# A change to a kernel

A Trainium2 kernel in raw Bass. Each change is traced through the code before it is run; then its result is given, and at the end why.

## The inputs

From the reference program:

~~~python
D_MODEL = 1024
BATCH = 1
SEQ = 256
DEPTH = 2
N_MIXERS = 4
D_FF = 2816
N_MOD = 9
EPS = 1e-6
Q_BLOCK = 128
GRID_W = 64
POOL_WINDOWS = (2, 4, 8, 16)
N_POOL = len(POOL_WINDOWS)
POOL_GROUP = D_MODEL // N_POOL
DIFF_HEADS = 8
DIFF_HEAD_DIM = D_MODEL // DIFF_HEADS // 2
DIFF_V_DIM = 2 * DIFF_HEAD_DIM
ROPE_THETA = 500000.0
ROT_DIM = DIFF_HEAD_DIM // 4
GQA_HEADS = 8
GQA_KV_HEADS = 2
GQA_HEAD_DIM = D_MODEL // GQA_HEADS
GQA_GROUP = GQA_HEADS // GQA_KV_HEADS
GQA_Q_DIM = GQA_HEADS * GQA_HEAD_DIM
GQA_KV_DIM = GQA_KV_HEADS * GQA_HEAD_DIM
AXIAL_THETA = 10000.0
AXIAL_DIM = GQA_HEAD_DIM // 2
CONV_WIDTH = 3
DEPTH_2 = 1
A_HEADS = 8
A_HEAD_DIM = 64
A_WIDTH = A_HEADS * A_HEAD_DIM
MOBA_BLOCK = 256
MOBA_TOPK = 3
MOBA_QCHUNK = 32
ROPE_THETA_2 = 10000.0
B_HEADS = 4
B_HEAD_DIM = 128
B_WIDTH = B_HEADS * B_HEAD_DIM
MLSTM_CHUNK = 64
CONV_WIDTH_2 = 4
D_FF_2 = ((8 * D_MODEL + 3 * 256 - 1) // (3 * 256)) * 256
NORM_EPS = 1e-6
IN_WIDTH = sum(IN_SIZES)
def setup_inputs(seed=0):
    out = dict(first_inputs(seed))
    for name, value in second_inputs(seed + 1).items():
        if name != "x":
            out[name + "_2"] = value
    return out
def setup_inputs(seed=0):
    import zlib
    import numpy as np
    out = dict(_drawn_inputs(seed))
    spreads = {}
    factors = {'norm_mix_g_2': 5.071,
     'b_igate_2': 200.0,
     'mlstm_norm_g_2': 23.625,
     'norm_ffn_g_2': 11.063,
     'norm_final_g_2': 21.585}
    for name, (base, spread) in spreads.items():
        noise = np.random.default_rng([zlib.crc32(name.encode()), seed]).standard_normal(out[name].shape)
        drawn = base * np.exp(spread * noise) if base else spread * noise
        out[name] = __import__('jax').numpy.asarray(drawn.astype(out[name].dtype))
    for name, factor in factors.items():
        out[name] = (out[name] * factor).astype(out[name].dtype)
    return out
~~~

## The kernel

This version passes the check below. Parts that the changes do not touch are left out, as marked.

~~~python
import math
from collections import namedtuple
from contextlib import ExitStack
import numpy as np
import concourse.bass as bass
from concourse import mybir
F32 = mybir.dt.float32
F32R = mybir.dt.float32r
ALU = mybir.AluOpType
ACT = mybir.ActivationFunctionType
AX = mybir.AxisListType
P = 128
D = 1024
S = 256
TB = S // P
KT = D // P
# ... lines 17 to 26 left out
A, B, T, M = 4, 5, 6, 7
# ... lines 28 to 37 left out
    def __init__(self, first, i=None, per=0):
        self.first, self.i, self.per = first, i, per
        self.at = first if i is None else i * per + first
# ... lines 41 to 48 left out
    def next(self, name):
        n = self.n.get(name, 0)
        self.n[name] = n + 1
        if self.i is None:
            return Nth(n)
        return Nth(n, self.i, self.per[name])
    def seen(self, name):
        n = self.n.get(name, 0)
        return n if self.i is None else self.i * self.per[name] + n
# ... lines 58 to 99 left out
def build(nc, d, out):
    ctx = ExitStack()
    def sb(name, cols, dt=F32, parts=P):
        return ctx.enter_context(nc.sbuf_tensor(name, [parts, cols], dt))
    def sem(name):
        return ctx.enter_context(nc.semaphore(name))
    with ctx:
        ps = ctx.enter_context(nc.psum_tensor("ps", [P, 8, BLK], F32))
        raw = sb("raw", RAW * PIECE)
        whi = sb("whi", RING * PIECE, F32R)
        wlo = sb("wlo", RING * PIECE, F32R)
        xres = sb("xres", TB * D)
        nthi = sb("nthi", KT * S, F32R)
        ntlo = sb("ntlo", KT * S, F32R)
        xn = sb("xn", TB * D)
        gate = sb("gate", D)
        hthi = sb("hthi", 2 * 2 * S, F32R)
        htlo = sb("htlo", 2 * 2 * S, F32R)
        arena = sb("arena", 9984)
        ident = sb("ident", P)
        ones = sb("ones", P)
        cols = sb("cols", 120)
        modb = sb("modb", 2 * NMOD * KT)
        modc = sb("modc", 2 * NMOD * KT)
        scol = sb("scol", KT)
        warm = sb("warm", 2)
        cact = sb("cact", KT)
        ss = sb("ss", 2)
        ssg = sb("ssg", 2)
        rstd = sb("rstd", 2)
        rboth = sb("rboth", 2)
# ... lines 131 to 136 stand in the diff
        ntl = ntlo[:, :].rearrange("p (k s) -> p k s", k=KT)
        hth = hthi[:, :].rearrange("p (b k s) -> p b k s", b=2, k=2)
        htl = htlo[:, :].rearrange("p (b k s) -> p b k s", b=2, k=2)
        C_NORM, C_C, C_MIX, C_FFN, C_CONV, C_POOL, C_FINAL = 0, 48, 56, 64, 72, 104, 112
# ... lines 141 to 157 left out
        def halves(buf, at):
            return [buf[:, at + 4 * MCH * i:at + 4 * MCH * (i + 1)].rearrange("p (k n) -> p k n", k=4) for i in range(2)]
        mbuf = [mraw, halves(arena, 5120)]
        mfirst = [mraw, mraw, halves(arena, 5504), halves(arena, 5504)]
# ... lines 162 to 164 left out
        row = arena[:, 9984 - D:9984]
        ar = Arena()
        ar.at = 4 * MCH * 2 + MCH + TB * FFW
# ... lines 168 to 171 left out
        qkv = ar.take(TB * 3 * D).rearrange("p (t n) -> p t n", t=TB)
# ... lines 173 to 205 left out
        ar.at = rest
# ... lines 207 to 210 left out
        hb = xn[:, 0:D].rearrange("p (h t n) -> p h t n", h=HB, t=TB)
# ... lines 212 to 222 left out
        filled = {b: sem(f"filled{b}") for b in (A, B, T, M)}
        xt_done, xn_dve, xn_act = sem("xt_done"), sem("xn_dve"), sem("xn_act")
        drained = {b: sem(f"drained{b}") for b in (A, B, T, M)}
# ... lines 226 to 235 left out
        gate_used, csum_done = sem("gate_used"), sem("csum_done")
# ... lines 237 to 241 left out
        cols_copied = sem("cols_copied")
        row_landed, band_landed, attn_landed, mix_landed, late_landed = (
            sem("row_landed"), sem("band_landed"), sem("attn_landed"), sem("mix_landed"), sem("late_landed"))
# ... lines 245 to 250 stand in the diff
            sem("pcols_ready"), sem("pcol_ready"), sem("shift_landed"), sem("shift_ready"))
        band_v, band_s = sem("band_v"), sem("band_s")
        lam_prod, lam_exp = sem("lam_prod"), sem("lam_exp")
# ... lines 254 to 259 left out
        gated, gab_ready, pick_landed = sem("gated"), sem("gab_ready"), sem("pick_landed")
# ... lines 261 to 271 left out
        MOD_HEAD = [(0, 4), (0, 16), (1, 14), None, None]
        MOD_STEP = [((0, 5), (0, 6)), ((0, 17),), ((1, 7),), ((1, 16),), ()]
        MOD_LOOP = [(0, 7), (1, 0), (1, 8), None, None]
        MOD_TURN = [None, None, None, (1, 17), None]
# ... lines 276 to 278 left out
        TURNS = 3
# ... lines 280 to 287 left out
        START = {"ffn0": 0, "pool": 33, "ffn1": 34, "ffn2": 67, "qkv": 100, "wo": 112, "ffn3": 116, "in": 149,
# ... lines 289 to 314 left out
        def broadcast(row, n):
            return row.rearrange("(a n) -> a n", a=1).to_broadcast([P, n])
        @block.sync
        def _(sp):
# ... lines 319 to 380 left out
            sp.dma_start(ident[:, :], d["ident"]).then_inc(ident_landed, 16)
# ... lines 382 to 406 left out
            sp.dma_start(out[0, P:2 * P, BLK:D], xnt[:, 1, BLK:D]).then_inc(out_done, 16)
# ... lines 408 to 411 left out
        def _(pe):
# ... lines 413 to 418 left out
            def bank(b):
                f = n.next(b)
                if f.first:
                    pe.wait_ge(drained[b], f.at)
                return ps[:, b, :]
# ... lines 424 to 427 left out
            def turned(t, h, first):
# ... lines 429 to 458 left out
            def down_block(w, par, t, start, stop, halves=(0, 1)):
                wh, wl = w
                for h in halves:
                    for k in range(2):
                        mm = three(ps[:, 2 * t + h, :], hth[:, par, k, t * P:(t + 1) * P],
                                   htl[:, par, k, t * P:(t + 1) * P], wh[:, k, h, :], wl[:, k, h, :],
                                   start and k == 0, stop and k == 1)
                return mm
# ... lines 467 to 485 left out
            def turn_inner():
# ... lines 487 to 489 left out
                for k in range(2):
                    for t in range(TB):
                        mm = pe.transpose(o[:, (2 * k + t) * P:(2 * k + t + 1) * P],
                                          sil[:, t, k * P:(k + 1) * P], ident[:, :])
                mm.then_inc(filled[T], 1)
            def turn_one(j, b, into=T):
                pe.wait_ge(drained[b], n.seen(b))
                o = bank(into)
                for k in range(2):
                    mm = pe.transpose(o[:, k * P:(k + 1) * P], sil[:, j, k * P:(k + 1) * P], ident[:, :])
# ... lines 500 to 507 left out
            def turn_chunk():
# ... lines 509 to 511 left out
                for q in range(MCH // P):
                    mm = pe.transpose(o[:, q * P:(q + 1) * P], acc[:, q * P:(q + 1) * P], ident[:, :])
# ... lines 514 to 523 left out
                mm.then_inc(filled[M], 1)
            def turn_row(kept):
                o = bank(M)
# ... lines 527 to 535 stand in the diff
                    mm = pe.transpose(o[:, q * P:(q + 1) * P], cols_[:, 4 * h + q:4 * h + q + 1].to_broadcast([P, P]), ident[:, :])
                mm.then_inc(filled[b], 1)
            def turn_join(blocks=(0, 1)):
                for t in blocks:
                    j = n.next("join").at
                    if j < TB:
                        pe.wait_ge(rdiag_ready, j + 1)
                    for h in range(2):
                        if j >= TB:
                            pe.wait_ge(xs_ready, 2 * (j - TB) + h + 1)
                        for q in range(4):
                            o, c = ps[:, 2 * t + h, q * P:(q + 1) * P], slice((4 * h + q) * P, (4 * h + q + 1) * P)
                            if j >= TB:
                                mm = pe.transpose(o, xnt[:, t, c], ident[:, :])
# ... lines 550 to 552 left out
            def keep_awake(b, count):
                pe.wait_ge(drained[b], n.seen(b))
                for _ in range(count):
                    pe.transpose(ps[:, b, 0:P], ident[:, :], ident[:, :])
            def turn_half(src, t, h):
                b = TURNED[t][h]
                o = bank(b)
                for q in range(4):
                    mm = pe.transpose(o[:, q * P:(q + 1) * P], src[:, t, (4 * h + q) * P:(4 * h + q + 1) * P], ident[:, :])
                mm.then_inc(filled[b], 1)
            def ffn_head(f):
                first, s = n.next("turned").at, n.next("sums").at
                w0, w1 = [], []
                o = bank(A)
                for h in range(2):
                    w0.append(views())
                    turned(0, h, first)
# ... lines 570 to 596 left out
                down_block(d0, 0, 1, True, False).then_inc(w_used, 1)
# ... lines 598 to 600 left out
            def first_head():
# ... lines 602 to 640 left out
                down_block(d0, 0, 1, True, False).then_inc(w_used, 1)
            def ffn_steps(f):
                def step(par, between=None, middle=None, behind=None):
# ... lines 644 to 646 left out
                    down_block(w, 1 - par, 0, False, False)
                    if middle:
                        middle()
                    down_block(w, 1 - par, 1, False, False).then_inc(w_used, 1)
# ... lines 651 to 653 left out
                step(0, middle=turn_chunk if len(MOD_STEP[f]) == 2 else None,
                     behind=turn_chunk if MOD_STEP[f] and not MOD_LOOP[f] else None)
                c = 2 if MOD_LOOP[f] else 0
                turns = TURNS - bool(MOD_TURN[f])
                with pe.Fori(0, turns) as i:
                    n.enter(i, {"piece": 6, A: 2, B: 2, T: 2, **({M: c, "chunk": c} if c else {})})
                    for e in range(2):
                        step(1 - e, turn_chunk if MOD_LOOP[f] else None)
                    n.leave(turns)
                if MOD_TURN[f]:
                    step(1, behind=turn_chunk)
                    step(0)
            def ffn(f, gated):
# ... lines 667 to 671 left out
                ffn_steps(f)
                columns(turn_chunk if MOD_LOOP[f] else None)
                d8 = down_piece()
# ... lines 675 to 680 stand in the diff
                    w.append(views())
                    mm = block_half(o, 0, h, w[h])
# ... lines 683 to 701 stand in the diff
                o = bank(B)
                for h in range(2):
                    block_half(o, 1, h, w[h]).then_inc(w_used, 1)
                if f in (1, 2, 3):
                    turn_join((0,))
                down_block(d9, 1, 1, False, False, halves=(0,))
                turn_one(1, B)
                down_block(d9, 1, 1, False, False, halves=(1,)).then_inc(w_used, 1)
                pe.wait_ge(drained[T], n.seen(T))
                if f == 4:
                    down_block(d10, 0, 1, False, True, halves=(0,)).then_inc(last_half, 1)
                    down_block(d10, 0, 1, False, True, halves=(1,)).then_inc(w_used, 1)
                else:
                    down_block(d10, 0, 1, False, True).then_inc(w_used, 1)
            def pool():
                o = [bank(A), bank(B), bank(T), ps[:, 1, :]]
                for t in range(TB):
# ... lines 719 to 725 left out
                    if t == 0:
                        sum_chunk()
                        pe.wait_ge(pcol_ready, 1)
                        gate_row(pcol, 0, M)
                gate_row(pcol, 1, M)
# ... lines 731 to 879 left out
            def second_mix():
# ... lines 881 to 908 left out
                def turn_gates():
                    pe.wait_ge(gated, 1)
# ... lines 911 to 1080 left out
            pe.transpose(o[:, 256:328], brow[1][:, :], ident[0:72, 0:72]).then_inc(filled[A], 1)
# ... lines 1082 to 1099 left out
        def _(act):
            n = Tally()
            own = Chain(act, act_chain)
            def make_hi():
# ... lines 1104 to 1108 left out
                nc.scalar.activation(whi[:, s * PIECE:(s + 1) * PIECE], raw[:, r * PIECE:(r + 1) * PIECE],
                                     ACT.Copy).then_inc(w_hi, 1)
# ... lines 1111 to 1113 left out
            def pass_by(*banks):
                for b in banks:
                    n.next(b)
                    if b in (A, B):
                        n.next(f"filled {b}")
            def full(b):
                pass_by(b)
                act.wait_ge(filled[b], n.seen(f"filled {b}" if b in (A, B) else b))
                return ps[:, b, :]
# ... lines 1123 to 1135 left out
            def inner_hi(par):
                o = full(T)
                nc.scalar.activation(hthi[:, par * BLK:(par + 1) * BLK], o, ACT.Copy).then_inc(ht_hi, 1)
# ... lines 1139 to 1146 left out
            def gate_row(h, b, scale):
                o = full(b)
                nc.scalar.activation(gate[:, h * BLK:(h + 1) * BLK], o, ACT.Copy, scale=scale).then_inc(drained[b], 1)
# ... lines 1150 to 1164 left out
            def x_hi(t, j):
                for h in range(2):
                    act.wait_ge((xn_dve, xn_act)[h], 2 * j + t + 1)
                    nc.scalar.activation(nth[:, 4 * h:4 * h + 4, t * P:(t + 1) * P],
                                         xnt[:, t, h * BLK:(h + 1) * BLK].rearrange("p (k s) -> p k s", k=4),
                                         ACT.Copy).then_inc(nt_hi, 1)
            def gained_squares(t):
# ... lines 1172 to 1174 left out
                nc.scalar.activation(junk, xnt[:, t, :], ACT.Square, scale=D ** -0.5, accum_out=ssg[:, t:t + 1]).then_inc(zq_done, 1)
            def scaled_rows(t, two_norms=False):
# ... lines 1177 to 1182 left out
                for h in range(2):
                    c = slice(h * BLK, (h + 1) * BLK)
                    nc.scalar.activation(xnt[:, t, c], x[:, t, c], ACT.Copy, scale=r[:, t:t + 1]).then_inc(xs_ready, 1)
            def join(g_cols, shift, splits, tail=None, silu_at=None, gated=False):
                j = n.next("join").at
                squares(0)
                ahead = min(splits[0], 1)
                split(ahead)
                scaled_rows(0)
                split(splits[0] - ahead)
                if tail is not None:
                    gated_half(1, full_at(B, tail + 1))
                    second_half(0, j, g_cols, shift)
                    one_hi(0, 1)
                    x_hi(0, j)
                    split(splits[1])
                else:
                    split(splits[1])
                    second_half(0, j, g_cols, shift)
                    x_hi(0, j)
                split(splits[2])
                if silu_at is not None:
                    nc.scalar.activation(warm[:, silu_at:silu_at + 1], ident[:, 0:1], ACT.Silu)
                squares(1)
                split(splits[3])
                if gated:
                    gated_half(0, full(A))
                scaled_rows(1)
                return j
# ... lines 1212 to 1247 left out
            def scaled_tiles(k0, j):
                act.wait_ge(g_ready, j)
                g_cols, shift = scol, mod_cols(0, 0)
# ... lines 1251 to 1254 left out
            def half_hi(t, h):
                act.wait_ge((xn_dve, xn_act)[t], h + 1)
                nc.scalar.activation(nth[:, 4 * h:4 * h + 4, t * P:(t + 1) * P],
                                     xnt[:, t, h * BLK:(h + 1) * BLK].rearrange("p (k s) -> p k s", k=4), ACT.Copy).then_inc(nt_hi, 1)
# ... lines 1259 to 1298 left out
            def turned_half_hi(t, h, b):
                o = full(b)
                nc.scalar.activation(nth[:, 4 * h:4 * h + 4, t * P:(t + 1) * P],
                                     o.rearrange("p (k s) -> p k s", k=4), ACT.Copy).then_inc(nt_hi, 1)
# ... lines 1303 to 1308 left out
            def keep_row(dst):
                o = full(M)
                nc.scalar.activation(dst, o[0:1, :], ACT.Copy).then_inc(drained[M], 1)
                n.next(M)
            def ffn_steps(f):
                step(0, 0)
                skip_chunk(MOD_HEAD[f])
                for c in MOD_STEP[f]:
                    skip_chunk(c)
                c = 2 if MOD_LOOP[f] else 0
                turns = TURNS - bool(MOD_TURN[f])
                with act.Fori(0, turns) as i:
                    n.enter(i, {"piece": 6, A: 2, B: 2, T: 2, f"filled {A}": 2, **({M: c} if c else {})})
                    for e in range(2):
                        step(1 - e)
                        skip_chunk(MOD_LOOP[f])
                    n.leave(turns)
                if MOD_TURN[f]:
                    step(1)
                    skip_chunk(MOD_TURN[f])
                    step(0)
            def ffn(f, j, cols_, gated):
                if f == 0:
                    first_head()
                else:
                    ffn_head(f, j, *cols_)
                ffn_steps(f)
                split(3)
# ... lines 1337 to 1356 stand in the diff
                    act.wait_ge(pcols_ready, 1)
                    for k in range(KT):
                        nc.scalar.activation(mixed[:, k, :], mixed[:, k, :], ACT.Copy, scale=mod_cols(0, 3)[:, k:k + 1])\
                          .then_inc(shift_ready, 1)
                return START[f"ffn{f}"] + 29
            def scaled_band(t):
                act.wait_ge(rstd_done, TB + t + 1)
                nc.scalar.activation(band[:, 2:4, t, :], band[:, 2:4, t, :], ACT.Copy, scale=rstd[:, t:t + 1]).then_inc(band_s, 1)
            def pool():
                squares(0)
                split(2)
                gated_half(1, full_at(B, START["ffn0"] + 30))
# ... lines 1369 to 1374 left out
                pass_by(A, B, T)
                row = n.next("gate")
                act.wait_ge(gate_used, 2 * row.at)
                for g in range(4):
                    if g % 2 == 0:
                        gate_row(g // 2, M, 1.0)
                    act.wait_ge(pool_mixed, 2 * g + 2)
                    nc.scalar.activation(nth[:, 2 * g:2 * g + 2, :], mixed[:, 2 * g:2 * g + 2, :], ACT.Copy)\
                      .then_inc(pool_hi, 1)
                split(1)
            def diff_attention(j, g_cols, shift):
                def keep(b, t, o):
                    nc.scalar.activation(pair_of(t, 0), o.rearrange("p (g n) -> p g n", g=2), ACT.Copy).then_inc(drained[A], 1)
                def block(b):
                    act.wait_ge(qkv_full, b + 1)
                    o = ps[:, (b + 1) % 2, :]
                    if b < 3:
                        e = nc.scalar.activation(pair_of(0, b + 1), o.rearrange("p (g n) -> p g n", g=2), ACT.Copy)
# ... lines 1393 to 1395 left out
                def turned_qk(h):
                    o = full(T)
                    nc.scalar.activation(qkT[:, h % 2, 0:S], o[:, 0:S], ACT.Copy, scale=HD1 ** -0.5)
                    nc.scalar.activation(qkT[:, h % 2, S:2 * S], o[:, S:2 * S], ACT.Copy).then_inc(drained[T], 1)
# ... lines 1400 to 1411 left out
                def weights(h):
                    o = full(T)
                    if h == 4:
                        act.wait_ge(gate_used, 2 * n.seen("gate"))
                    nc.scalar.activation(avT_of[h].rearrange("p t k q -> p (t k q)"), o, ACT.Copy).then_inc(drained[T], 1)
# ... lines 1417 to 1429 left out
                for h in range(7):
# ... lines 1431 to 1438 left out
                    if h == 6:
                        for t in range(TB):
                            act.wait_ge(early_turned, t + 1)
                            nc.scalar.activation(nth[:, 0:4, t * P:(t + 1) * P],
                                                 ps[:, 2 * t + 1, :].rearrange("p (k s) -> p k s", k=4),
                                                 ACT.Copy).then_inc(nt_hi, 1)
# ... lines 1445 to 1456 left out
                act.wait_ge(gate_used, 2 * row.at)
# ... lines 1458 to 1460 left out
            def second_mix(j, g_cols):
                def keep(b, t, o):
                    nc.scalar.activation(convin[:, b, t, :], o, ACT.Copy).then_inc(drained[A], 1)
# ... lines 1464 to 1477 left out
                def others(b, dst, func=ACT.Copy):
                    act.wait_ge(w_used, START["in"] + 2 * b + 7)
# ... lines 1480 to 1504 left out
                nc.scalar.activation(r1, r1, ACT.Exp, scale=-1.0).then_inc(rows_done, 1)
# ... lines 1506 to 1508 left out
                def decays(h):
                    pass_by(T, A)
                    act.wait_ge(decay_in, h + 1)
                    nc.scalar.activation(decay, decay, ACT.Exp, scale=-1.0).then_inc(decay_out, 1)
# ... lines 1513 to 1524 left out
                def turned_pair():
                    o = full(T)
                    nc.scalar.activation(qTa, o[:, 0:S], ACT.Copy, scale=HDA ** -0.5)
                    nc.scalar.activation(kTa, o[:, S:2 * S], ACT.Copy).then_inc(drained[T], 1)
# ... lines 1529 to 1543 left out
                for h in range(HA + 1):
# ... lines 1545 to 1549 left out
                    if h:
# ... lines 1551 to 1565 left out
                        nc.scalar.activation(paT, o[:, 0:3 * P], ACT.Copy).then_inc(drained[M], 1)
# ... lines 1567 to 1591 left out
            norm = scol, mod_cols(0, 0)
# ... lines 1593 to 1599 left out
            norm = scol, mod_cols(0, 6)
            j = join(*norm, (0, 0, 0, 1))
            at = ffn(1, j, norm, True)
            norm = scol, mod_cols(1, 0)
            j = join(*norm, (2, 1, 1, 0), tail=at)
            at = ffn(2, j, norm, True)
            norm = scol, mod_cols(1, 3)
            j = join(*norm, (2, 1, 1, 0), tail=at)
            diff_attention(j, *norm)
            norm = scol, mod_cols(1, 6)
            j = join(*norm, (0, 0, 1, 1), silu_at=0, gated=True)
            at = ffn(3, j, norm, True)
            norm = scol, None
            j = final_join(norm[0], at)
            second_mix(j, norm[0])
            norm = cols[:, C_FFN:C_FFN + KT], None
# ... lines 1616 to 1627 left out
            nc.scalar.activation(xnt[:, 1, 0:BLK], xnt[:, 1, 0:BLK], ACT.Copy, scale=rstd[:, 1:2]).then_inc(y_ready, 1)
        @block.vector
        def _(dve):
# ... lines 1631 to 1643 left out
            def pass_by(*banks):
                for b in banks:
                    n.next(b)
                    if b in (A, B):
                        n.next(f"filled {b}")
            def full(b):
                pass_by(b)
                dve.wait_ge(filled[b], n.seen(f"filled {b}" if b in (A, B) else b))
                return ps[:, b, :]
# ... lines 1653 to 1790 left out
            def ffn_steps(f):
# ... lines 1792 to 1812 left out
                else:
# ... lines 1814 to 1817 left out
                    if MOD_STEP[f]:
                        keep_turned(chunk_at(*MOD_STEP[f][0]))
                c = 2 if MOD_LOOP[f] else 0
                turns = TURNS - bool(MOD_TURN[f])
                with dve.Fori(0, turns) as i:
                    n.enter(i, {"piece": 6, A: 2, f"filled {A}": 2, B: 2, T: 2, "silu": 4, "inner": 2,
                                **({M: c, "chunk": c, "sum": c} if c else {})})
                    for e in range(2):
                        if c:
                            step(1 - e, i * 8 + (chunk_at(*MOD_LOOP[f]) + 4 * (e - 1)))
# ... lines 1828 to 1832 left out
                if MOD_TURN[f]:
# ... lines 1834 to 1837 left out
                    keep_turned(chunk_at(*MOD_TURN[f]))
# ... lines 1839 to 1841 left out
            def ffn(f, j, cols_, gated):
                if f == 0:
                    first_head()
                else:
                    ffn_head(f, j, *cols_)
                ffn_steps(f)
                if f == 0:
                    norm_cols(norm_col(0, 1), mod_cols(0, 4))
                    v.engine_nop().then_inc(pcols_ready, 1)
# ... lines 1851 to 1856 stand in the diff
                split(1)
                inner_lo(1)
                if c:
                    add_chunk(halves=(1,), of=c)
                if f == 3:
                    split(1)
                pass_by(A)
                product(0, A)
                one_lo(0, 0)
                if c:
# ... lines 1867 to 1883 stand in the diff
                    dve.wait_ge(sums_read[t], s.at + 1)
                    v.engine_nop().then_inc(gate_used, 1)
                    v.tensor_tensor(x[:, t, :], x[:, t, :], xnt[:, t, :], ALU.add).then_inc(x_ready, 1)
                else:
                    v.tensor_tensor(x[:, t, :], x[:, t, :], o, ALU.add).then_inc(sums_read[t], 1)
                    dve.wait_ge(sums_read[t], s.at + 1)
                    v.engine_nop().then_inc(x_ready, 1)
                n.next("x")
# ... lines 1892 to 1898 left out
            def norm_cols(g_cols, scale):
                dve.wait_ge(drained[M], n.seen(M))
                own.link(v.scalar_tensor_tensor(scol[:, :], scale, 1.0, g_cols, ALU.add, ALU.mult))
                own.wait()
            def first_half(t, j, g_cols, shift):
                dve.wait_ge(xt_done, 4 * j + 2 * t + 1)
                for k in range(4):
                    e = v.tensor_scalar(xnt[:, t, k * P:(k + 1) * P], ps[:, 2 * t, k * P:(k + 1) * P],
                                        g_cols[:, k:k + 1], None if shift is None else shift[:, k:k + 1],
                                        ALU.mult, *(() if shift is None else (ALU.add,)))
                e.then_inc(xn_dve, 1)
            def x_lo(t, halves=(0, 1)):
                for h in halves:
                    dve.wait_ge(nt_hi, n.next("turned half").at + 1)
# ... lines 1913 to 1916 left out
            def pool_join(g_cols, shift, scale, last):
                j = n.next("join").at
                norm_cols(g_cols, scale)
                v.engine_nop().then_inc(g_ready, 1)
                joined(0, last, (M, M))
                joined(1, last, (M, M))
                dve.wait_ge(rstd_done, n.next("rstd").at + 1)
                n.next("rstd")
                split(1)
                first_half(0, j, scol[:, :], shift)
# ... lines 1927 to 1933 stand in the diff
                    g_cols = scol[:, :]
                v.engine_nop().then_inc(g_ready, 1)
                joined(0, last, gated)
                split(splits[0])
                n.next("rstd")
                if tail:
                    n.next(B)
                    product(1, B)
                first_half(0, j, g_cols, shift)
                if tail:
                    one_lo(0, 1)
                x_lo(0)
                split(splits[1])
                joined(1, last, gated)
                r = n.next("rstd").at
                if hold:
                    dve.wait_ge(rstd_done, r + 1)
                split(splits[2])
                return j, (g_cols, shift)
            def final_join(g_cols, last):
                j = n.next("join").at
# ... lines 1955 to 1961 stand in the diff
                n.next("rstd")
                n.next(B)
                product(1, B)
# ... lines 1965 to 1971 stand in the diff
                n.next("rstd")
                return j, (scol[:, :], None)
            def blocks_head(j, cols_, p, keep, ahead=None):
                pass_by(A)
                first_half(1, j, *cols_)
                split(1)
                x_lo(1)
                keep(1, 0, full(B))
                if ahead is not None:
# ... lines 1981 to 1985 left out
            def turned_half_lo(t, h, b):
                pass_by(b)
                dve.wait_ge(nt_hi, n.next("turned half").at + 1)
# ... lines 1989 to 1999 left out
            def mix(g):
                o = full((A, B, T)[g]) if g < 3 else ps[:, 1, :]
# ... lines 2002 to 2009 left out
            def mixed_lo(g):
                dve.wait_ge(pool_hi, g + 1)
# ... lines 2012 to 2018 stand in the diff
                n.next(B)
                product(1, B)
                one_lo(0, 1)
# ... lines 2022 to 2028 stand in the diff
                mix(0)
                mix(1)
# ... lines 2031 to 2036 left out
                pass_by(M, M)
            def diff_attention(j, cols_):
                def keep(b, t, o):
                    v.tensor_copy(qkv[:, t, 2 * D:2 * D + BLK], o).then_inc(drained[B], 1)
                def others(b):
                    dve.wait_ge(w_used, START["qkv"] + 2 * b + 7)
# ... lines 2043 to 2045 left out
                    else:
                        e = v.tensor_copy(qkv[:, 1, 2 * D + BLK:3 * D], o)
# ... lines 2048 to 2057 left out
                blocks_head(j, cols_, START["qkv"], keep, lam_sums)
# ... lines 2059 to 2093 left out
                for h in range(8):
# ... lines 2095 to 2101 left out
                    if h == 6:
                        for t in range(TB):
                            dve.wait_ge(nt_hi, n.next("turned half").at + 1)
# ... lines 2105 to 2115 left out
            def second_mix(j, cols_):
                def keep(b, t, o):
                    v.tensor_copy(convin[:, b, t, :], o).then_inc(drained[B], 1)
                def others(b, dst):
                    dve.wait_ge(w_used, START["in"] + 2 * b + 7)
# ... lines 2121 to 2134 left out
                v.tensor_tensor(gz, o[:, 0:16].rearrange("p (t g) -> p t g", t=TB),
                                gbias.unsqueeze(1).to_broadcast([P, TB, 8]), ALU.add).then_inc(gated, 1)
# ... lines 2137 to 2306 left out
                def gated_branch(t):
# ... lines 2308 to 2310 left out
                    else:
                        dve.wait_ge(w_used, START["in"] + 25)
# ... lines 2313 to 2349 left out
            o = full(A)
# ... lines 2351 to 2359 left out
            def normed(layer, j):
                return {"g_cols": norm_col(layer, j), "shift": mod_cols(layer, 3 * j), "scale": mod_cols(layer, 3 * j + 1)}
            j, norm = n.next("join").at, (scol[:, :], mod_cols(0, 0))
            ffn(0, j, norm, True)
# ... lines 2364 to 2372 stand in the diff
            j, norm = final_join(cols[:, C_MIX:C_MIX + KT], START["in"] - 1)
            second_mix(j, norm)
            j, norm = join(cols[:, C_FFN:C_FFN + KT], None, splits=(1, 1, 0), last=START["ffn4"] - 1, gated=None)
            ffn(4, j, norm, False)
            joined(0, START["end"] - 1, None)
# ... lines 2378 to 2385 left out
            for h in range(2):
                if h == 0:
                    dve.wait_ge(last_half, 1)
                else:
                    dve.wait_ge(w_used, START["end"] + 1)
# ... lines 2391 to 2398 left out
            v.tensor_scalar(xnt[:, 1, BLK:D], xnt[:, 1, BLK:D], rstd[:, 1:2], None, ALU.mult).then_inc(y_half, 1)
        @block.gpsimd
        def _(pool):
# ... lines 2402 to 2411 left out
            def load_own_chunk(layer, chunk, i, behind=(), halves=(0, 1)):
                src = d["mod_w"][layer].rearrange("(k p) n -> p k n", p=P)
                for h in halves:
# ... lines 2415 to 2418 left out
            def load_loop(f):
                layer, first = MOD_LOOP[f]
                with pool.Fori(0, TURNS) as i:
                    n.enter(i, {"chunk": 2})
# ... lines 2423 to 2428 stand in the diff
                if MOD_TURN[f]:
                    pool.wait_ge(w_used, START[f"ffn{f}"] + 8)
                    load_chunk(*MOD_TURN[f])
                if MOD_LOOP[f]:
                    load_loop(f)
                if MOD_NINTH[f]:
# ... lines 2435 to 2440 stand in the diff
                g.tensor_scalar(ss[:, t:t + 1], ss[:, t:t + 1], 1.0 / D, EPS, ALU.mult, ALU.add)\
                 .then_inc(rstd_v, 1)
                pool.wait_ge(rstd_v, r + 1)
# ... lines 2444 to 2452 left out
                if turn:
                    pool.wait_ge(rstd_done, r + 1)
                    g.tensor_scalar(rdiag[:, t * P:(t + 1) * P], ident[:, :], rstd[:, t:t + 1], None, ALU.mult)\
# ... lines 2456 to 2472 left out
                g.tensor_tensor(x1, tmp[0], tmp[1], ALU.subtract)
                own.link(g.tensor_tensor(x2, tmp[2], tmp[3], ALU.add))
            def skip(k=1, **kw):
# ... lines 2476 to 2482 stand in the diff
                rms(turn=False, two_norms=two_norms)
            for h in range(2):
                for j in (2, 0):
                    load_own_chunk(*MOD_FIRST[j], j, halves=(h,))
# ... lines 2487 to 2498 left out
            skip(a=1, m=6)
            pool.wait_ge(raw_landed[1], 64)
            load_chunk(*MOD_HEAD[0])
            pool.wait_ge(w_hi, 7)
            load_chunk(*MOD_STEP[0][0])
            load_chunk(*MOD_STEP[0][1])
            load_loop(0)
            load_chunk(*MOD_NINTH[0])
# ... lines 2507 to 2512 stand in the diff
            banks_of(0)
            load_chunk(*MOD_POOL, behind=1)
            rms(turn=False)
            load_chunk(*MOD_HEAD[1], behind=1)
            skip(a=1, b=1, t=1, m=3)
            join()
# ... lines 2519 to 2524 left out
            pool.dma_start(subln, broadcast(d["diff_subln_g"], P)).then_inc(attn_landed, 16)
            pool.dma_start(rope1.rearrange("p c t j -> p (c t j)"), d["rope1"]).then_inc(attn_landed, 16)
            pool.dma_start(lamrow, broadcast(d["diff_lambda"].rearrange("a j -> (a j)"), 256)).then_inc(attn_landed, 16)
            load_chunk(*MOD_HEAD[2])
            join()
            load_chunks(2)
            banks_of(2)
            join()
            pool.wait_ge(attn_landed, 48)
            half = ROT // 2
            def rope_heads(t, f):
                heads = qkv[:, t, 0:2 * D].rearrange("p (i f h j) -> p i f h j", i=2, f=4, j=HD1)[:, :, f]
# ... lines 2537 to 2545 left out
            for t in range(TB):
                skip(a=1, b=1)
# ... lines 2548 to 2574 left out
            pool.dma_start(row, broadcast(d["final_g"], D)).then_inc(row_landed, 16)
# ... lines 2576 to 2579 left out
            pool.dma_start(gbias[:, 0:4], broadcast(d["b_igate_2"][0], 4)).then_inc(mix_landed, 16)
            pool.dma_start(gbias[:, 4:8], broadcast(d["b_fgate_2"][0], 4)).then_inc(mix_landed, 16)
# ... lines 2582 to 2597 left out
            pool.dma_start(norm_b, broadcast(d["mlstm_norm_g_2"][0], 512)).then_inc(late_landed, 16)
# ... lines 2599 to 2602 left out
            pool.dma_start(row, broadcast(d["norm_final_g_2"], D)).then_inc(row_landed, 16)
# ... lines 2604 to 2606 left out
            g.tensor_scalar(ss[:, 1:2], ss[:, 1:2], 1.0 / D, EPS, ALU.mult, ALU.add).then_inc(rstd_v, 1)
            pool.wait_ge(rstd_v, r + 1)
            pool.wait_ge(sq_done, r + 2)
            g.tensor_scalar(ss[:, 1:2], ssg[:, 1:2], 1.0 / D, ss[:, 1:2], ALU.mult, ALU.add).then_inc(rstd_v, 1)
# ... lines 2611 to 2625 left out
~~~

## The check

Each version is built for the chip and then run in the instruction-level simulator with its race detector on. The run must end, and the outputs must be finite and agree with the reference within bounds. A version can fail by a data race, a semaphore race, a deadlock, NaN or inf, wrong values, a read of memory that it has not written, or a refusal by the build. The simulator fills memory that was never written with NaN and refuses most reads of bytes that still belong to an earlier tile.

## Change 1, to the kernel above

~~~diff
--- before.py
+++ after.py
@@ -131,6 +131,7 @@
         rdiag = sb("rdiag", TB * P)
         power = sb("power", 2)
         small = sb("small", 96)
+        grow = sb("grow", P)[0:KT, :]
         x = xres[:, :].rearrange("p (t n) -> p t n", t=TB)
         xnt = xn[:, :].rearrange("p (t n) -> p t n", t=TB)
         nth = nthi[:, :].rearrange("p (k s) -> p k s", k=KT)
@@ -245,6 +246,9 @@
         consts_set, cact_ready = sem("consts_set"), sem("cact_ready")
         out_done, y_ready, y_half = sem("out_done"), sem("y_ready"), sem("y_half")
         last_half, z_row = sem("last_half"), sem("z_row")
+        gate_sent, gate_landed = sem("gate_sent"), sem("gate_landed")
+        gate_rows = nc.dram_tensor("gate_rows", (4, D), F32, kind="Internal").ap()
+        GATE_JOIN = (0, 2, 3, 5)
         dve_chain, pool_chain, act_chain = sem("dve_chain"), sem("pool_chain"), sem("act_chain")
         pool_diff, pool_mixed, pool_hi, pool_lo = sem("pool_diff"), sem("pool_mixed"), sem("pool_hi"), sem("pool_lo")
         pcols_ready, pcol_ready, shift_landed, shift_ready = (
@@ -527,9 +531,9 @@
                 for q in range(MCH // P):
                     mm = pe.matmul(o[:, q:q + 1], kept[:, q * P:(q + 1) * P], ones[0:1, 0:1], start=True, stop=True)
                 mm.then_inc(filled[M], 1)
-            def gate_rows(cols_, banks=(M, T)):
-                for h, b in enumerate(banks):
-                    gate_row(cols_, h, b)
+            def turn_gate(cols_):
+                o = bank(M)
+                pe.transpose(o[0:KT, 0:P], cols_, ident[:, :]).then_inc(filled[M], 1)
             def gate_row(cols_, h, b):
                 o = bank(b)
                 for q in range(4):
@@ -675,6 +679,8 @@
                 pe.wait_ge(drained[T], n.seen(T))
                 down_block(d8, 0, 0, False, False)
                 turn_inner()
+                if gated is not None:
+                    turn_gate(gated)
                 w = []
                 o = bank(A)
                 for h in range(2):
@@ -683,19 +689,14 @@
                 mm.then_inc(filled[A], 1)
                 d9 = down_piece()
                 pe.wait_ge(drained[T], n.seen(T))
-                down_block(d9, 1, 0, False, False, halves=(0, 1) if gated is not None else (0,))
+                down_block(d9, 1, 0, False, False, halves=(0,))
                 if MOD_NINTH[f]:
                     turn_chunk()
                 turn_one(0, A)
-                if gated is not None:
-                    gate_row(gated, 0, B)
-                else:
-                    down_block(d9, 1, 0, False, False, halves=(1,))
+                down_block(d9, 1, 0, False, False, halves=(1,))
                 d10 = down_piece()
                 pe.wait_ge(drained[T], n.seen(T))
                 down_block(d10, 0, 0, False, True).then_inc(sums_done, 1)
-                if gated is not None:
-                    gate_row(gated, 1, M)
                 down_block(d8, 0, 1, False, False).then_inc(w_used, 1)
                 if MOD_LAST[f]:
                     sum_chunk()
@@ -1337,20 +1338,17 @@
                 inner()
                 split(1)
                 inner_hi(1)
+                if gated:
+                    n.next("gate")
+                    o = full(M)
+                    nc.scalar.activation(grow, o[0:KT, 0:P], ACT.Copy, scale=0.5).then_inc(drained[M], 1)
                 skip_chunk(MOD_NINTH[f])
                 if f == 3:
                     split(1)
                 gated_half(0, full(A))
                 one_hi(0, 0)
-                if gated:
-                    g = n.next("gate")
-                    if g.first:
-                        act.wait_ge(gate_used, 2 * g.at)
-                    gate_row(0, B, 0.5)
                 if f < 3:
                     split(1)
-                if gated:
-                    gate_row(1, M, 0.5)
                 skip_chunk(MOD_LAST[f])
                 if f == 0:
                     act.wait_ge(shift_landed, 16)
@@ -1851,6 +1849,8 @@
                 split(2)
                 if MOD_LOOP[f]:
                     keep_turned(chunk_at(*MOD_LOOP[f]) + 4 * (2 * TURNS - 1))
+                if gated:
+                    pass_by(M)
                 split(1)
                 c = MOD_NINTH[f] and add_chunk(halves=(0,))
                 inner()
@@ -1867,17 +1867,17 @@
                     keep_turned(chunk_at(*MOD_NINTH[f]))
                 if MOD_LAST[f]:
                     add_chunk()
-                if gated:
-                    pass_by(M, B)
-            def joined(t, last, gated=(M, B)):
+            def joined(t, last, gated=None):
                 s = n.next(f"sums {t}")
                 if t == 0:
                     dve.wait_ge(sums_done, s.at + 1)
                 else:
                     dve.wait_ge(w_used, last + 2)
                 o = ps[:, 2 * t:2 * t + 2, :].rearrange("p b n -> p (b n)")
-                if gated:
-                    if t == 0:
+                if gated is not None:
+                    if t == 0 and gated in range(4):
+                        dve.wait_ge(gate_landed, 16 * (gated + 1))
+                    elif t == 0:
                         for b in gated:
                             dve.wait_ge(drained[b], n.seen(b))
                     v.tensor_tensor(xnt[:, t, :], o, gate[:, :], ALU.mult).then_inc(sums_read[t], 1)
@@ -1927,7 +1927,7 @@
                 x_lo(0)
                 split(3)
                 return j, (scol[:, :], shift)
-            def join(g_cols, shift, splits, last, gated=(M, B), scale=None, tail=False, hold=False):
+            def join(g_cols, shift, splits, last, gated=None, scale=None, tail=False, hold=False):
                 j = n.next("join").at
                 if scale is not None:
                     norm_cols(g_cols, scale)
@@ -1955,7 +1955,7 @@
                 own.link(v.tensor_tensor(scol[:, :], g_cols, cols[:, C_FINAL:C_FINAL + KT], ALU.mult))
                 own.wait()
                 v.engine_nop().then_inc(g_ready, 1)
-                joined(0, last)
+                joined(0, last, 3)
                 gained(0)
                 dve.wait_ge(rboth_done, 1)
                 split(1)
@@ -1965,7 +1965,7 @@
                 first_half(0, j, scol[:, :], None)
                 one_lo(0, 1)
                 x_lo(0)
-                joined(1, last)
+                joined(1, last, 3)
                 gained(1)
                 dve.wait_ge(rboth_done, 2)
                 split(1)
@@ -2012,7 +2012,7 @@
                 v.tensor_tensor(ntl[:, 2 * g:2 * g + 2, :], mixed[:, 2 * g:2 * g + 2, :],
                                 nth[:, 2 * g:2 * g + 2, :].bitcast(F32), ALU.subtract).then_inc(pool_lo, 1)
             def pool():
-                joined(0, START["pool"] - 1)
+                joined(0, START["pool"] - 1, 0)
                 split(1)
                 keep_chunk(chunk_at(*MOD_LAST[0]))
                 c = add_chunk(halves=(0,))
@@ -2022,7 +2022,7 @@
                 dve.wait_ge(band_landed, 16)
                 scaled_band(0)
                 add_chunk(halves=(1,), of=c)
-                joined(1, START["pool"] - 1)
+                joined(1, START["pool"] - 1, 0)
                 keep_chunk(chunk_at(*MOD_POOL))
                 scaled_band(1)
                 dve.wait_ge(shift_ready, KT)
@@ -2364,9 +2364,9 @@
             pool()
             j, norm = pool_join(**normed(0, 2), last=START["ffn1"] - 1)
             ffn(1, j, norm, True)
-            j, norm = join(**normed(1, 0), splits=(2, 1, 1), last=START["ffn2"] - 1, tail=True)
+            j, norm = join(**normed(1, 0), splits=(2, 1, 1), last=START["ffn2"] - 1, gated=1, tail=True)
             ffn(2, j, norm, True)
-            j, norm = join(**normed(1, 1), splits=(2, 1, 1), last=START["qkv"] - 1, tail=True, hold=True)
+            j, norm = join(**normed(1, 1), splits=(2, 1, 1), last=START["qkv"] - 1, gated=2, tail=True, hold=True)
             diff_attention(j, norm)
             j, norm = join(**normed(1, 2), splits=(0, 0, 1), last=START["ffn3"] - 1, gated=(M, T), hold=True)
             ffn(3, j, norm, True)
@@ -2423,6 +2423,14 @@
                     for e in range(2):
                         load_chunk(layer, i * 2 + (first + e))
                     n.leave(TURNS)
+            def pass_gate(f):
+                turned = len(MOD_STEP[f]) + bool(MOD_HEAD[f]) + bool(MOD_TURN[f]) + (2 * TURNS if MOD_LOOP[f] else 0)
+                pool.wait_ge(drained[M], n.seen(M) + 2 * (f == 0) + turned + 1)
+                pool.dma_start(gate_rows[f].rearrange("(j p) -> j p", p=P), grow).then_inc(gate_sent, 16)
+                pool.wait_ge(gate_sent, 16 * (f + 1))
+                if f:
+                    pool.wait_ge(gate_used, 2 * GATE_JOIN[f])
+                pool.dma_start(gate[:, :], broadcast(gate_rows[f], D)).then_inc(gate_landed, 16)
             def load_chunks(f):
                 for c in MOD_STEP[f]:
                     load_chunk(*c)
@@ -2435,6 +2443,7 @@
                     load_chunk(*MOD_NINTH[f])
                 if MOD_LAST[f]:
                     load_chunk(*MOD_LAST[f])
+                pass_gate(f)
             def rms_of(t, turn=True, two_norms=False):
                 r = n.next("rstd").at
                 pool.wait_ge(sq_done, r + 1)
@@ -2476,7 +2485,7 @@
                 for name, b in (("a", A), ("b", B), ("t", T), ("m", M)):
                     n.n[b] = n.n.get(b, 0) + kw.get(name, 0) * k
             def banks_of(f, gated=True):
-                skip(a=11, b=11 + gated - (f == 0), t=14 - (f == 0),
+                skip(a=11, b=11 - (f == 0), t=14 - (f == 0),
                      m=2 * (f == 0) + len(MOD_STEP[f]) + sum(bool(m[f]) for m in (MOD_HEAD, MOD_TURN, MOD_NINTH, MOD_LAST)) + (2 * TURNS if MOD_LOOP[f] else 0)
                      + gated)
             def join(two_norms=False):
@@ -2507,6 +2516,7 @@
             pool.wait_ge(acc_step, 11 * KT)
             pool.dma_start(band.rearrange("p g t s -> p (g t s)"), d["band"]).then_inc(band_landed, 16)
             pool.dma_start(mixed.rearrange("p k s -> p (k s)"), broadcast(d["bsum"], KT * S)).then_inc(shift_landed, 16)
+            pass_gate(0)
             load_chunk(*MOD_LAST[0], behind=1)
             pool.wait_ge(drained[M], n.seen(M) + 4)
             g.tensor_tensor(pcol, mod_cols(0, 5), cols[:, C_POOL:C_POOL + KT], ALU.mult).then_inc(pcol_ready, 1)
~~~

### Trace

1. Hunks in order.
   - 131: new SBUF tensor `grow`, 128 fp32 columns, used as [8, 128].
   - 245: semaphores `gate_sent` and `gate_landed`, DRAM `gate_rows` (4, 1024), `GATE_JOIN`.
   - 527: `gate_rows()` on PE becomes `turn_gate`, bank M.
   - 675/683: `turn_gate` comes after `turn_inner`; the gate fills of B and M are removed; the d9 blocks are split by halves for every f.
   - 1337: ACT copies M to `grow` times 0.5; two `gate_row` calls and a `gate_used` wait go.
   - 1851/1867: DVE passes M earlier and no longer passes B; `joined` takes an int or a tuple.
   - 1927 to 2364: the join arguments become 0, 1, 2, 3.
   - 2423/2435/2507: Pool's `pass_gate`. 2476: `banks_of` loses one B.

2. Values. The old row put `cols_[:, 4h+q]` on columns (4h+q)·128 onward. The new transpose of [128, 8] gives [8, 128], and `"(j p) -> j p"` stores row j at j·128. Element j·128+p is cols[p, j] in both. The 0.5 is kept in the ACT copy. The identity spans the input's 128 partitions and fp32 goes out to PSUM. ACT may read PSUM, and the DMAs touch only SBUF and DRAM, so these operands are legal.

3. Are the gate columns ready at the earlier place? A chunk is 512 columns, two per vector.
   - f=0 needs chunks 4 and 5: `MOD_HEAD[0]` and the first of `MOD_STEP[0]`.
   - f=1 needs 16 and 17: HEAD and STEP.
   - f=2 needs (1,4) and (1,5), made by the loop from (1,0) in f=1.
   - f=3 needs (1,16), a STEP, and (1,17), the TURN. This is the latest one. `turn_gate` calls `bank(M)`, which waits until the (1,17) fill is drained. `keep_turned` is left out, but `norm_cols` reads modulation columns right after a wait on `drained[M]`, so the drain stands for the stored column.

4. Fill count of M on PE before `turn_gate`, with one fill in the left-out head. f=0: head 1, `middle` 1, loop 2·3=6, `columns` 1, so 9, plus 2 extra that can sit only in `first_head`. Pool's `turned` is 2+1+0+6=9, and with 2·(f==0) and the final 1 it waits seen+12, the gate's drain. f=1 and f=2: 1+6+1=8, `turned`=1+1+6=8. f=3: `behind` 1 and the turn 1, `turned`=1+0+1=2. NINTH is turned after the gate and is not counted, as it should be.

5. ACT count: HEAD, STEP, LOOP or TURN are skipped in `ffn_steps`, then `full(M)` for the gate, then `skip_chunk(MOD_NINTH[f])`. DVE: `keep_turned` of the last loop chunk, then `pass_by(M)`, then NINTH. All three engines agree with PE. Two engines increment `drained[M]`, but each next fill waits for the prior drain, so the increments are in order.

6. Bank B. PE loses one fill; ACT loses `gate_row(0, B)`, DVE loses the B in `pass_by(M, B)`, and Pool's `banks_of` goes from 11+gated to 11. For the ungated f=4 both give 11. The next PE `bank(B)` still waits for the preceding drain.

7. Does `turn_gate` block PE forever? It needs the `columns` chunk drained, and DVE's `keep_turned` stands before `inner()`. PE has just passed `turn_inner`, which needs DVE's product, so the chunk has been kept or is kept with no need of later PE work. ACT's drain follows `inner_hi(1)`, which depends on `turn_inner`, issued earlier on PE. No cycle there.

8. Does Pool block? `pass_gate(0)` stands before the load of `MOD_LAST[0]`. The gate needs HEAD, STEP and LOOP, loaded earlier; `add_chunk` for LAST comes after the gate on DVE. For f=1..3 it is last in `load_chunks`, and the `join()` that needs squares follows. DVE's `joined(0)` waits on `gate_landed`, which needs Pool, ACT and earlier PE and DVE instructions. `turn_join((0,))` is later on PE than `turn_gate`. The exact calls of `load_chunks(1)` and `(3)` are left out; `load_chunks(2)` precedes `banks_of(2)`, the base that step 4 needs.

9. Overwriting `gate`. Joins using it are ffn0, pool, ffn1, ffn2, attention, ffn3, each adding 2 to `gate_used`. `GATE_JOIN` (0,2,3,5) gives waits 4, 6, 10 for f=1, 2, 3: all earlier reads are done. In the other direction, ACT's pool rows wait `gate_used` ≥ 2·1, since `n.next("gate")` is kept; DVE adds these only after reading rows it had waited for with `gate_landed` ≥ 16. Attention's h==4 write waits 8 in the same manner.

10. DRAM round trip. The Trainium skill's DMA page says two DMAs on one queue are not ordered and the reader's issuer must wait for the full completion count. `pool.wait_ge(gate_sent, 16 * (f + 1))` stands between them. Only one such DMA per semaphore is in flight, so totals 16, 32, 48, 64 are unambiguous.

11. Is `grow` overwritten while its DMA reads? The next ACT write comes a whole ffn later. Its chain is: `gate_sent` waited by Pool, the broadcast issued, `gate_landed` waited by DVE, then `x_ready`/`gate_used` and the norm work ACT waits on. Ordered.

12. `joined` dispatch. `(M, M) in range(4)` and `(M, T) in range(4)` are False, so tuples reach the `elif`. An int at t=1 enters neither wait; t=0 waited already. Default None is used only by the ffn4 join; ffn1 and ffn2 pass 1 and 2, `final_join` 3, `pool` 0.

13. Space. Printed fp32 tensors without the rings come to 22,292 words, 89,168 B. A piece is taken as 2048 words (33 pieces hold 3·1024·2816 weights), 8192 B. RAW and RING are left out. Fifteen pieces would make 212,048 B; with `grow` 212,560 B, below about 212,800 B by about 250 B, and small-tensor padding to 32 B takes about 144 B more. Fewer pieces leave ample room. Tight at worst, not over.

14. Weighing: the riskiest new access is the DMA write of `gate` from Pool, closed by `pool.wait_ge(gate_used, 2 * GATE_JOIN[f])` before it and `dve.wait_ge(gate_landed, 16 * (gated + 1))` after it. The residual doubts are hidden Pool counts and space. The forecast is that the version passes.

Verdict before the run: it passes the check (chance of passing: 80 in 100).

### Result

The version passed the check. It also gave the right result on a Trainium2 chip.

## Why change 1 passed

A near version deadlocked:

~~~text
DeadlockException: Deadlock detected!
simulate(): machine quiescent with 22 timeline(s) still parked — deadlock:
  core 0 I-10476: parked on SemWait { wait: SyncWait { sync_type: semaphore, id: 147, ant_name: Some("sq_done"), wait_mode: sem_ge_imm, wait_value: Some(3), wait_reg: None }, receive_overhead_ns: 35 }
  core 0 I-10933: parked on SemWait { wait: SyncWait { sync_type: semaphore, id: 104, ant_name: Some("w_lo"), wait_mode: sem_ge_reg, wait_value: None, wait_reg: Some("SP_tmp_216") }, receive_overhead_ns: 0 }
[cut]
~~~

From that version to this one:

~~~diff
--- before.py
+++ after.py
@@ -2440,12 +2440,9 @@
                 if MOD_LOOP[f]:
                     load_loop(f)
-                if f == 0:
-                    pass_gate(f)
                 if MOD_NINTH[f]:
                     load_chunk(*MOD_NINTH[f])
                 if MOD_LAST[f]:
                     load_chunk(*MOD_LAST[f])
-                if 0 < f < 4:
-                    pass_gate(f)
+                pass_gate(f)
             def rms_of(t, turn=True, two_norms=False):
                 r = n.next("rstd").at
@@ -2520,4 +2517,5 @@
             pool.dma_start(band.rearrange("p g t s -> p (g t s)"), d["band"]).then_inc(band_landed, 16)
             pool.dma_start(mixed.rearrange("p k s -> p (k s)"), broadcast(d["bsum"], KT * S)).then_inc(shift_landed, 16)
+            pass_gate(0)
             load_chunk(*MOD_LAST[0], behind=1)
             pool.wait_ge(drained[M], n.seen(M) + 4)
~~~

The easiest place to break was the first gate's passage on Pool. In the four joins that follow the gated FFNs (the first is in DVE's `pool()`; `pool_join` still takes its gate from ACT's rows), DVE now takes the gate from a DMA: `joined(0, START["pool"] - 1, 0)` waits `gate_landed` ≥ 16, which only `pass_gate(0)` can supply first. For f = 0 Pool loads its chunks in line (`load_chunk(*MOD_HEAD[0])`, both steps, `load_loop(0)`), so a call inside `load_chunks` does not serve it. The line that holds is the in-line `pass_gate(0)`, placed before `load_chunk(*MOD_LAST[0], behind=1)` and the next `rms(turn=False)`.

The near version kept its f = 0 call inside `load_chunks` and had none in line. Its message shows a wait for `sq_done` 3. After the first two norms that is Pool's wait in `rms_of`, r = 2, likely in that `rms(turn=False)`. The likely chain is that DVE stays at `gate_landed` 16, `x_ready` is withheld, ACT's `squares(0)` does not run, and SP's `w_lo` wait starves behind DVE's splits. The message does not print DVE's wait.

This rule comes from the code: every awaited increment needs an issued producer. The DRAM round trip rests on the DMA page's rule that the issuer waits for the full completion, met by `pool.wait_ge(gate_sent, 16 * (f + 1))`.

The trace in hindsight. Step 8 decided it: `pass_gate(0)` is issued, and its own wait needs only work queued earlier. Step 4's recount holds: 2 + 9 + 1 = 12.

Step 6 is false in "goes from 11+gated to 11": `- (f == 0)` stays, so f = 0 goes from 11 to 10, others gated from 12 to 11. Step 12 is false in "Default None is used only by the ffn4 join": that join writes `gated=None` itself, and no printed join relies on the default.

Step 4's head fill and two extra fills, step 3's `keep_turned`, step 8's `load_chunks` calls and step 13's fifteen pieces rested on left-out lines or a guess. The passing result settles the space, Pool counts and order of waits for this version.

To carry over. When a hand-off moves to another engine's DMA, check that each awaited value has an issued producer, including iterations the producing engine writes in line instead of through its shared helper, and that the producer stands before that engine's next wait on the consumer.
